# A change to a kernel

A Trainium2 kernel in raw Bass. Each change is traced through the code before it is run; then its result is given, and at the end why.

## The inputs

From the reference program:

~~~python
D_MODEL = 1024
BATCH = 1
SEQ = 256
DEPTH = 2
N_META = 16
EPS = 1e-6
SSD_D_INNER = 2 * D_MODEL
SSD_HEAD_DIM = 64
SSD_HEADS = SSD_D_INNER // SSD_HEAD_DIM
SSD_GROUPS = 8
SSD_HPG = SSD_HEADS // SSD_GROUPS
SSD_STATE = 128
SSD_CONV = 4
SSD_CHUNK = 128
SSD_CONV_DIM = SSD_D_INNER + 2 * SSD_GROUPS * SSD_STATE
SSD_IN_DIM = SSD_D_INNER + SSD_CONV_DIM + SSD_HEADS
MLA_HEADS = 16
MLA_NOPE = 64
MLA_ROPE = 32
MLA_V = 64
MLA_QK = MLA_NOPE + MLA_ROPE
MLA_Q_RANK = 384
MLA_KV_RANK = 256
MLA_IN_DIM = MLA_Q_RANK + MLA_KV_RANK + MLA_ROPE
ROPE_THETA = 10000.0
ATTN_BLOCK = 128
D_FF = 4 * D_MODEL
N_SSD_LAYERS = (DEPTH + 1) // 2
N_MLA_LAYERS = DEPTH // 2
N_MEM = 256
RMS_EPS = 1e-6
N_SUBNORMS = 6
ML_HEADS = 4
ML_QK_DIM = D_MODEL // 2 // ML_HEADS
ML_V_DIM = D_MODEL // ML_HEADS
ML_CHUNK = 64
ML_GATE_CAP = 15.0
ML_IN_WIDTH = 2 * ML_HEADS * ML_QK_DIM + 2 * D_MODEL + 2 * ML_HEADS
SB_HEADS = 16
SB_HEAD_DIM = D_MODEL // SB_HEADS
SB_BLOCK = 128
XA_HEADS = 4
def setup_inputs(seed=0):
    out = dict(first_inputs(seed))
    for name, value in second_inputs(seed + 1).items():
        if name != "x":
            out[name + "_2"] = value
    return out
def setup_inputs(seed=0):
    import zlib
    import numpy as np
    out = dict(_drawn_inputs(seed))
    spreads = {}
    factors = {'ssd_norm': 2.672,
     'mla_q_a_norm': 8.0,
     'mla_kv_a_norm': 8.0,
     'mla_q_norm': 8.0,
     'mla_k_norm': 8.0,
     'mem_norm_gain_2': 28.159,
     'ml_head_gain_2': 51.136,
     'norm_gains_2': 4.818}
    for name, (base, spread) in spreads.items():
        noise = np.random.default_rng([zlib.crc32(name.encode()), seed]).standard_normal(out[name].shape)
        drawn = base * np.exp(spread * noise) if base else spread * noise
        out[name] = __import__('jax').numpy.asarray(drawn.astype(out[name].dtype))
    for name, factor in factors.items():
        out[name] = (out[name] * factor).astype(out[name].dtype)
    return out
~~~

## The kernel

This version passes the check below. Parts that the changes do not touch are left out, as marked.

~~~python
from contextlib import ExitStack
import concourse.bass as bass
from concourse import mybir
ALU = mybir.AluOpType
ACT = mybir.ActivationFunctionType
AX = mybir.AxisListType
F32 = mybir.dt.float32
F32R = mybir.dt.float32r
T1 = 272
T2 = 256
NMETA = 16
TILES = [(0, 16), (16, 128), (144, 128)]
LATENT = (3, 4, 5, 0, 1, 2)
QUART = [(0, 6), (6, 6), (12, 5), (17, 5)]
LOGS = "natural_log_exp_and_others"
EXPS = "exp_and_others"
# ... lines 17 to 23 stand in the diff
               ("qan", 3), ("kvan", 2), ("qn", 1), ("kn", 1), ("kn1", 1), ("memn", 8), ("ng", 96), ("gatb", 1),
               ("hg", 8)]:
    COLS[_n] = (_at, _w)
    _at += _w
NCOL = _at
NFIRST = COLS["ntge"][0]
KC = {
    "dt": 8, "ssd": 8, "ssdo": 8, "up0": 8, "down0": 8, "up1": 8, "down1": 8,
    "mlain": 8, "wqb": 3, "wk": 2, "wv": 8, "mlao": 8,
    "gate": 8, "mlin": 8, "mlo": 8, "sbqkv": 8, "sbo": 8,
    "xq0": 8, "xkv0": 8, "xo0": 8, "xq1": 8, "xkv1": 8, "xo1": 8, "gu0": 8, "gu1": 8,
    "fd0_6": 6, "fd0_5": 5, "fd1_6": 6, "fd1_5": 5,
}
NRAW = 4
NWS = 4
LEAD = 3
LEAD_LO = 2
def make_plan():
    p = [("dt", 0, 0)]
    p += [("ssd", 0, m) for m in range(48)]
    p += [("ssdo", r, m) for r in range(2) for m in range(8)]
    def mlp(l):
        up = [[(f"up{l}", 0, 8 * q + j) for j in range(8)] for q in range(4)]
        down = [[(f"down{l}", q, m) for m in range(8)] for q in range(4)]
        return up[0] + up[1] + down[0] + up[2] + down[1] + up[3] + down[2] + down[3]
    p += mlp(0)
    p += [("mlain", 0, j) for j in LATENT]
    p += [("wk", 0, c) for c in range(8)] + [("wqb", 0, h) for h in range(2)] + [("wv", 0, k) for k in range(2)]
    p += [("wqb", 0, h) for h in range(2, 16)]
    p += [("mlao", 0, m) for m in range(8)]
    p += mlp(1)
    xkv = [[(f"xkv{l}", 0, m) for m in range(16)] for l in range(2)]
    def out(name, fill):
        return [(name, 0, m) for m in range(8)] + fill
    def ffn(l):
        up = [[(f"gu{l}", 0, 2 * (c0 + j) + e) for j in range(n) for e in range(2)] for c0, n in QUART]
        down = [[(f"fd{l}_{n}", q % 2, m) for m in range(8)] for q, (c0, n) in enumerate(QUART)]
        return up[0] + up[1] + down[0] + up[2] + down[1] + up[3] + down[2] + down[3]
    p += [("gate", 0, 0)] + [("mlin", 0, m) for m in range(24)]
    p += xkv[0][0:6] + out("mlo", xkv[0][6:14])
    p += [("xq0", 0, m) for m in range(8)] + xkv[0][14:16] + out("xo0", xkv[1][0:5])
    p += ffn(0) + xkv[1][5:10]
# ... lines 66 to 73 left out
NORMS = {"mix0": ("lnmix", 0, 0, T1), "mlp0": ("lnmlp", 0, 0, T1), "mla": ("lnmix", 1, 0, T1),
         "mlp1": ("lnmlp", 1, NMETA, T2), "ml": ("ng", 0, NMETA, T2), "xa0": ("ng", 2, NMETA, T2),
         "ffn0": ("ng", 4, NMETA, T2), "sb": ("ng", 6, NMETA, T2), "xa1": ("ng", 8, NMETA, T2),
# ... lines 77 to 91 left out
    def then_inc(self, sem, n):
        return self
class Queue:
    def __init__(self, eng):
        self.eng, self.seen, self.i, self.fed, self.tab, self.root = eng, {}, 0, 0, "", None
    def wait_ge(self, sem, n):
        if self.eng is None:
            return
        assert n >= 1, sem.name
        if self.seen.get(sem.name, 0) < n:
            self.seen[sem.name] = n
            self.eng.wait_ge(sem, n)
# ... lines 104 to 108 left out
    def matmul(self, o, l, r, start, stop, skip=False):
        return self.eng.matmul(o, l, r, start=start, stop=stop, skip_group_check=skip) if self.eng else Nothing()
    def transpose(self, o, i, ident):
        return self.eng.transpose(o, i, ident) if self.eng else Nothing()
    def activation(self, o, i, f, scale=1.0, bias=0.0, accum=None):
        if self.eng is None:
            return Nothing()
        if accum is None:
            return self.eng.activation(o, i, f, bias=bias, scale=scale)
        return self.eng.activation(o, i, f, bias=bias, scale=scale, accum_out=accum)
# ... lines 119 to 143 left out
    def mset(self, o, v):
        return self.eng.memset(o, v) if self.eng else Nothing()
    def dma(self, o, i):
        return self.eng.dma_start(o, i) if self.eng else Nothing()
def bc(ap, n):
    return ap.unsqueeze(1).broadcast_to([ap.shape[0], n, ap.shape[1]])
def bl(ap, n):
    return ap.unsqueeze(2).broadcast_to([ap.shape[0], ap.shape[1], n])
def build_program(nc, cpack, xin, memin, W, out):
    with ExitStack() as ctx:
        def sb(name, shape, dt=F32):
            return ctx.enter_context(nc.sbuf_tensor(name, shape, dt))
# ... lines 156 to 158 left out
        def sig(name):
            sigs.append(Sig(sem(name)))
            return sigs[-1]
        cp = sb("cp", [128, NCOL])
        def cc(name, i=0, w=None, p0=0, p1=128):
            a, full = COLS[name]
            return cp[p0:p1, a + i:a + i + (full - i if w is None else w)]
        X = sb("X", [128, 8, T1])
        HNH = sb("HNH", [128, 8, T1], F32R)
        HNL = sb("HNL", [128, 8, T1], F32R)
        ASH = sb("ASH", [128, 16, T1], F32R)
        ASL = sb("ASL", [128, 16, T1], F32R)
        RAW = sb("RAW", [128, NRAW, 1024])
        WH = sb("WH", [128, NWS, 1024], F32R)
        WL = sb("WL", [128, NWS, 1024], F32R)
        SCR = sb("SCR", [128, 16128])
        Rbuf = sb("Rbuf", [128, 6, T1])
        SQ = sb("SQ", [128, 8, T1])
        TMP = sb("TMP", [128, 8, T1])
        MX2 = sb("MX2", [128, 16])
        RM = sb("RM", [128, T2])
# ... lines 180 to 184 left out
        at = [0]
# ... lines 186 to 210 left out
        def act_split(q, i):
            while q.fed < min(i + LEAD + 1, len(PLAN)):
# ... lines 213 to 218 left out
                q.activation(WH[:, j % NWS, 0:n], RAW[:, j % NRAW, 0:n], ACT.Copy).then_inc(*hi(j))
# ... lines 220 to 342 left out
            q.stt(w, w, -0.5 / D, r, ALU.mult, ALU.mult).then_inc(*nw(key, 1))
            q.wait_ge(*nw[key, 1])
            q.stt(r, w, 1.5, r, ALU.add, ALU.mult).then_inc(*rms(key))
        def act_norm(q, key, c, ready, free, d=None):
            gname, gi, t0, T = NORMS[key]
            x = X[:, c, t0:t0 + T]
            q.wait_ge(*ready)
            if free:
                q.wait_ge(*free)
            q.activation(HNH[:, c, 0:T] if d is None else d, x, ACT.Copy, cc(gname, gi * 8 + c, 1)).then_inc(*high(key, c))
            act_square(q, key, c, x, T, ready)
        def dve_norm(q, key, c, h=None, d=None):
            gname, gi, t0, T = NORMS[key]
            if h is None:
                h, d = HNH[:, c, 0:T], HNL[:, c, 0:T]
            q.wait_ge(*high[key, c])
            q.stt(d, X[:, c, t0:t0 + T], cc(gname, gi * 8 + c, 1), h.bitcast(F32), ALU.mult, ALU.subtract).then_inc(*hn(key, c))
        def act_part(q, tag, c, dst, src, free, *ready, scale=1.0):
            for w in ready:
                q.wait_ge(*w)
            if free:
                q.wait_ge(*free)
            q.activation(dst, src, ACT.Copy, scale).then_inc(*ah(tag, c))
        def dve_part(q, tag, c, dst, src, h):
            q.wait_ge(*ah[tag, c])
            q.tt(dst, src, h.bitcast(F32), ALU.subtract).then_inc(*al(tag, c))
        U = carve(2, T1)
        G6 = carve(3, 6, T1)
        YB = carve(2, 2, T1)
        dtT = carve(6, T1)
        dtk = carve(3, 32)
        adk = carve(3, 32)
        acs = carve(3, 32)
        dte = carve(2, 32)
        dec = carve(32)
        aex = carve(1)
        cbm = carve(2, 128)
        xdt = carve(2, 256)
        xdd = carve(2, 256)
        btk = carve(2, 128)
        EE = carve(2, 512)
# ... lines 384 to 391 stand in the diff
        dtd, dta = sig("dt_dve"), sig("dt_act")
        dtp = sig("dt_pe")
        ident, tap, tanh, silu = sig("conv_base"), sig("conv_tap"), sig("tanh"), sig("silu")
        prep_b, prep_a = sig("prep_b"), sig("prep_a")
        cbd, xdtd, xddd, btkd = sig("cb_masked"), sig("xdt"), sig("xdd"), sig("bt")
        cex, cem = sig("c_decay"), sig("c_scaled")
        rel, dexp, weighed = sig("decay_relu"), sig("decay_exp"), sig("weighed")
        yps, sps = sig("y_ps"), sig("state_ps")
        sta0, stv, sta1 = sig("state0"), sig("state1_decayed"), sig("state1")
        ytake, gated, vrow = sig("y_taken"), sig("y_gated"), sig("y_normed")
        def ssd_channel(n):
            g, j = divmod(n, 6)
            return 2 * g + j if j < 2 else (16 + g if j == 2 else 24 + g)
        FIRST = 6
        def ssd_source(n):
            return U[:, n % 2, :] if n < FIRST else bank_of(1 + n)[:, 0:T1]
        def ssd_ready(n):
            return evd[1 + n] if n < FIRST else use[1 + n]
        def ssd_read(n):
            return tap[n, 2] if n % 6 < 4 else silu[n]
        def ssd_cores(n):
            c = [(g, n - 6 * g - 5) for g in range(8) if 1 <= n - 6 * g - 5 <= 13]
            return c[::-1] if n < 48 else c
        def ssd_tile(g, i):
            o, L = TILES[i]
            return o, L, (3 * g + i) % 2
        def before(g, i, n):
            p = 3 * g + i - n
            return divmod(p, 3) if p >= 0 else None
        def pe_dt_core(q, k):
            b = banks[3]
            if k == 0:
                q.wait_ge(*dtd["adt"])
                for i, (o, L) in enumerate(TILES):
                    q.transpose(b[0:L, 64 * i:64 * i + 32], dtT[0:32, 0, o:o + L], cc("ident", 0, 32, 0, 32))
                    t = q.transpose(b[0:L, 64 * i + 32:64 * i + 64], dtT[0:32, 5, o:o + L], cc("ident", 0, 32, 0, 32))
                t.then_inc(*dtp(0))
            else:
                q.wait_ge(*dta["tok"])
                for i, (o, L) in enumerate(TILES):
                    q.matmul(b[0:L, 64 * i:64 * i + 32], cc("tri", 0, L, 0, L), adk[0:L, i, :], True, True)
                    t = q.matmul(b[:, 64 * i + 32:64 * i + 64], cc("ones", 0, 128, 0, L), adk[0:L, i, :], True, True)
                t.then_inc(*dtp(1))
        def pe_prepare(q, g, i):
            o, L, z = ssd_tile(g, i)
            G = G6[:, g % 3]
            b, a = banks[3], banks[4]
            p = before(g, i, 1)
            if p is None:
                q.wait_ge(*dtd["to_end", 1])
                q.wait_ge(*dta["dec"])
            else:
                q.wait_ge(*(btkd[p] if p[1] < 2 else xdtd[p]))
            q.wait_ge(*silu[6 * g + 3])
            q.matmul(b[0:L, 0:L], G[:, 2, o:o + L], G[:, 3, o:o + L], True, True)
            q.transpose(b[0:L, 128:256], G[:, 0, o:o + L], cc("ident"))
            t = q.transpose(b[0:L, 256:384], G[:, 1, o:o + L], cc("ident"))
            if i < 2:
                t = q.transpose(b[0:L, 384:512], G[:, 2, o:o + L], cc("ident"))
# ... lines 451 to 461 stand in the diff
            E4 = EE[:, z, :].rearrange("p (h l) -> p h l", h=4)
            p = before(g, i, 1)
            if p is not None:
                q.wait_ge(*ytake[p])
            q.wait_ge(*weighed[g, i])
            q.wait_ge(*xdtd[g, i])
            if i:
                q.wait_ge(*(sta0[g] if i == 1 else sta1[g]))
                q.wait_ge(*cem[g, i])
            for h in range(4):
                o_ = yb[64 * (h % 2):64 * (h % 2) + 64, 128 * (h // 2):128 * (h // 2) + L]
                t = q.matmul(o_, xdt[0:L, z, 64 * h:64 * h + 64], E4[0:L, h, 0:L], True, i == 0)
                if i:
                    t = q.matmul(o_, STA[:, i - 1, 64 * h:64 * h + 64], CE[:, 128 * h:128 * h + 128], False, True)
            t.then_inc(*yps(g, i))
            if i < 2:
                if i:
                    q.wait_ge(*sta0[g])
                elif g:
                    q.wait_ge(*sta1[g - 1])
                q.wait_ge(*btkd[g, i])
                q.wait_ge(*xddd[g, i])
                q.matmul(sbk[:, 0:256], btk[:, i, :], xdd[:, i, :], True, True).then_inc(*sps(g, i))
        def pe_group_sums(q, key, s, T, free):
            q.wait_ge(*free)
            for c in range(2):
                q.wait_ge(*square[key, c])
                t = q.matmul(SUMS[:, 0:T], cc("ones"), SQ[:, 2 * s + c, 0:T], c == 0, c == 1)
            t.then_inc(*summed(key))
        def pe_ssd_core(q, g, k):
            if k == 1:
                pe_prepare(q, g, 0)
            elif k == 2:
                pe_prepare(q, g, 1)
            elif k == 3:
                pe_apply(q, g, 0)
            elif k == 5:
                pe_apply(q, g, 1)
                pe_prepare(q, g, 2)
            elif k == 7:
                pe_apply(q, g, 2)
            elif k == 11:
# ... lines 504 to 518 left out
                if n in (1, 3):
                    pe_dt_core(q, n // 2)
            ax = as_chunks("ssd", 0, 16, T1)
            for m in range(8):
                for g, k in ssd_cores(48 + m):
                    pe_ssd_core(q, g, k)
                pe_block(q, "ssdo", 0, m, T1, ax[0:8])
            begun = []
            for n in range(56, 61):
                for g, k in ssd_cores(n):
                    pe_ssd_core(q, g, k)
                if n < 59:
                    i = q.block("ssdo", 1, n - 56)
                    pe_bank_free(q, i)
                    q.wait_ge(*lo[i])
                    pe_chunks(q, i, T1, ax[8:16], 0, 6)
                    begun.append(i)
            for m in range(8):
                if m < 3:
                    pe_chunks(q, begun[m], T1, ax[8:16], 6, 8)
                else:
                    pe_block(q, "ssdo", 1, m, T1, ax[8:16])
                pe_feed(q, "mlp0", m, T1, rms["ssd", 7])
        def act_dt(q):
            d = [dtT[0:32, k, :] for k in range(6)]
            q.activation(aex[0:32, :], cc("alog", 0, 1, 0, 32), ACT.Exp).then_inc(*dta("a"))
            q.wait_ge(*evd[0])
            q.activation(d[1], d[0], ACT.Abs, 1.0, cc("dtb", 0, 1, 0, 32)).then_inc(*dta("abs"))
            q.wait_ge(*dta["abs"])
            q.activation(d[1], d[1], ACT.Exp, -1.0).then_inc(*dta("exp"))
            q.wait_ge(*dta["exp"])
            q.activation(d[3], d[1], ACT.Identity, 1.0, cc("one", 0, 1, 0, 32)).then_inc(*dta("1+e"))
            q.activation(d[5], d[0], ACT.Relu, 1.0, cc("dtb", 0, 1, 0, 32)).then_inc(*dta("relu"))
            q.wait_ge(*dta["1+e"])
            q.activation(d[2], d[3], ACT.Ln).then_inc(*dta("ln"))
            q.wait_ge(*dta["ln"])
            q.activation(d[0], d[2], ACT.Exp, -1.0).then_inc(*dta("1/"))
        def act_dt_core(q, k):
            b = banks[3]
            q.wait_ge(*dtp[k])
            if k == 0:
                for i, (o, L) in enumerate(TILES):
# ... lines 561 to 567 stand in the diff
                for i, (o, L) in enumerate(TILES):
                    q.activation(acs[0:L, i, :], b[0:L, 64 * i:64 * i + 32], ACT.Copy).then_inc(*dta("acs", i))
                q.activation(dec[:, :], b[:, 96:128], ACT.Exp).then_inc(*dta("dec"))
                for i in range(2):
# ... lines 572 to 577 stand in the diff
            E4 = EE[:, z, :].rearrange("p (h l) -> p h l", h=4)
            A4 = a[:, :].rearrange("p (h l) -> p h l", h=4)
            if i < 2:
                q.wait_ge(*xdtd[g, i])
                if g:
                    q.wait_ge(*sps[g - 1, i])
                else:
                    q.wait_ge(*spare["btk"])
                q.activation(btk[0:L, i, :], b[0:L, 384:512], ACT.Copy).then_inc(*btkd(g, i))
            q.wait_ge(*prep_a[g, i])
            if i:
                p = (g, 1) if i == 2 else (g - 1, 2)
                if p[0] >= 0:
                    q.wait_ge(*yps[p])
                q.activation(CE[:, :], a[:, :], ACT.Exp).then_inc(*cex(g, i))
            p = before(g, i, 2)
            if p is not None:
                q.wait_ge(*yps[p])
            for h in range(4):
                t = q.activation(E4[0:L, h, 0:L], A4[0:L, h, 0:L], ACT.Relu, -1.0, acs[0:L, i, 4 * g + h:4 * g + h + 1])
            t.then_inc(*rel(g, i))
            q.wait_ge(*rel[g, i])
            q.activation(E4[0:L, :, 0:L], E4[0:L, :, 0:L], ACT.Exp, -1.0).then_inc(*dexp(g, i))
        def act_ssd_core(q, g, k):
            s = g % 2
            key = ("ssd", g)
            if k == 1:
                act_prepare(q, g, 0)
            elif k == 2:
                act_prepare(q, g, 1)
            elif k == 3:
                q.wait_ge(*sps[g, 0])
                if g:
                    q.wait_ge(*yps[g - 1, 1])
                    q.wait_ge(*stv[g - 1])
# ... lines 613 to 619 stand in the diff
            elif k == 11:
                act_table(q, key, row(RG0 + s, T1), T1, 256, vrow[g - 2, 1] if g > 1 else None)
            elif k == 13:
                for c in range(2):
                    act_part(q, "ssd", 2 * g + c, ASH[:, 2 * g + c, 0:T1], TMP[:, 6 + c, 0:T1],
                             use[AT["ssd", 0, FIRST - 1]], vrow[g, c], scale=cc("ssdn", 2 * g + c, 1))
        def act_ssd_item(q, n):
            if n >= 2:
                q.wait_ge(*silu[n - 2])
            q.table(EXPS)
            d = TMP[:, 3 + n % 2, 0:T1]
            if n % 6 < 4:
                q.wait_ge(*tap[n, 2])
                q.activation(d, TMP[:, n % 3, 0:T1], ACT.Tanh).then_inc(*tanh(n))
            else:
                q.wait_ge(*ssd_ready(n))
                q.activation(d, ssd_source(n), ACT.Tanh, 0.5).then_inc(*tanh(n))
        def act_normed(q, c):
            q.wait_ge(*xn[c])
            q.activation(HNH[:, c, 0:T1], SQ[:, c, 0:T1], ACT.Copy, cc("lnmix", c, 1)).then_inc(*nh(c))
        def act_ssd(q):
            q.table(LOGS)
            q.wait_ge(s_cp[0], 16)
            for c in range(8):
                act_norm(q, "mix0", c, (s_x[c // 2], 16), None, ASH[:, 8 + c, 0:T1])
            act_split(q, -LEAD)
            act_table(q, "mix0", row(RST, T1), T1, 1024)
            act_block(q, "dt", 0, 0, T1)
            act_dt(q)
            for n in range(48):
                act_block(q, "ssd", 0, n, T1)
                if n % 6 < 4:
                    ch = ssd_channel(n)
                    q.wait_ge(*halved["b"])
                    q.wait_ge(*ssd_ready(n))
                    if n >= 3:
                        q.wait_ge(*silu[n - 3])
                    q.activation(TMP[:, n % 3, 0:T1], ssd_source(n), ACT.Identity, cc("convw", 96 + ch, 1),
                                 cc("convb", ch, 1)).then_inc(*ident(n))
                if n < 4:
                    act_normed(q, 2 * n)
                    act_normed(q, 2 * n + 1)
# ... lines 662 to 697 left out
        def dve_dt_core(q, k):
            b = banks[3]
            if k == 0:
                q.wait_ge(*dtd["adt"])
                for i, (o, L) in enumerate(TILES):
                    q.scan(dtT[0:32, 3, o:o + L], cc("ones", 0, L, 0, 32), dtT[0:32, 5, o:o + L], 0.0, ALU.mult,
                           ALU.add).then_inc(*acd("scanned", i))
            else:
# ... lines 706 to 711 left out
                q.wait_ge(*aca["high"])
                q.tt(ACS[32:64, :], dtT[0:32, 3, :], ACS[0:32, :].bitcast(F32), ALU.subtract).then_inc(*acd("low"))
# ... lines 714 to 738 left out
            o, L, z = ssd_tile(g, i)
            E4 = EE[:, z, :].rearrange("p (h l) -> p h l", h=4)
            q.wait_ge(*dexp[g, i])
            q.wait_ge(*cbd[g, i])
            q.tt(E4[0:L, :, 0:L], E4[0:L, :, 0:L], bc(cbm[0:L, z, 0:L], 4), ALU.mult).then_inc(*weighed(g, i))
        def dve_take(q, g, i):
            o, L, z = ssd_tile(g, i)
            G, y = G6[:, g % 3], YB[:, g % 2]
            if i == 1:
                q.wait_ge(*sta0[g])
                q.wait_ge(*dta["dec"])
                if g:
                    q.wait_ge(*yps[g - 1, 2])
                q.tt(STA[:, 1, :].rearrange("p (h d) -> p h d", h=4), STA[:, 0, :].rearrange("p (h d) -> p h d", h=4),
                     bl(dec[:, 4 * g:4 * g + 4], 64), ALU.mult).then_inc(*stv(g))
                q.wait_ge(*stv[g])
                q.wait_ge(*sps[g, 1])
                q.tt(STA[:, 1, :], STA[:, 1, :], banks[6][:, 0:256], ALU.add).then_inc(*sta1(g))
            q.wait_ge(*yps[g, i])
            q.wait_ge(*silu[6 * g + 1])
            if g > 1:
                q.wait_ge(*vrow[g - 2, 1])
            for c in range(2):
                t = q.stt(y[:, c, o:o + L], G[:, c, o:o + L], cc("ssdd", 2 * g + c, 1),
                          banks[5][:, 128 * c:128 * c + L], ALU.mult, ALU.add)
            t.then_inc(*ytake(g, i))
        def dve_ssd_core(q, g, k):
            s = g % 2
            key = ("ssd", g)
            y = YB[:, s]
            if k == 1:
                dve_prepare(q, g, 0)
            elif k == 2:
                dve_weigh(q, g, 0)
                dve_prepare(q, g, 1)
            elif k == 3:
                dve_weigh(q, g, 1)
                dve_take(q, g, 0)
            elif k == 5:
                dve_prepare(q, g, 2)
                dve_take(q, g, 1)
            elif k == 6:
# ... lines 781 to 786 stand in the diff
            elif k == 12:
                dve_newton(q, key, row(RG0 + s, T1), SUMS[:, 0:T1], 256, rough[key])
            elif k == 13:
                q.wait_ge(*rms[key])
                if g:
                    q.wait_ge(*al["ssd", 2 * g - 1])
                for c in range(2):
                    q.tt(TMP[:, 6 + c, 0:T1], y[:, c, :], row(RG0 + s, T1), ALU.mult).then_inc(*vrow(g, c))
                for c in range(2):
                    q.wait_ge(*ah["ssd", 2 * g + c])
                    q.stt(ASL[:, 2 * g + c, 0:T1], TMP[:, 6 + c, 0:T1], cc("ssdn", 2 * g + c, 1),
                          ASH[:, 2 * g + c, 0:T1].bitcast(F32), ALU.mult, ALU.subtract).then_inc(*al("ssd", 2 * g + c))
        def dve_silu(q, n):
            q.wait_ge(*tanh[n])
            if n >= 18:
                q.wait_ge(*gated[n // 6 - 3])
            v = TMP[:, n % 3, 0:T1] if n % 6 < 4 else ssd_source(n)
            q.stt(G6[:, n // 6 % 3, n % 6, :], TMP[:, 3 + n % 2, 0:T1], 1.0, v, ALU.add, ALU.mult).then_inc(*silu(n))
        def dve_taps(q, n):
            if n % 6 < 4:
                q.wait_ge(*ident[n])
                for k in range(3):
                    if k:
                        q.wait_ge(*tap[n, k - 1])
                    v = TMP[:, n % 3, 3 - k:T1]
                    q.stt(v, ssd_source(n)[:, 0:T1 - 3 + k], cc("convw", 32 * k + ssd_channel(n), 1), v, ALU.mult,
                          ALU.add).then_inc(*tap(n, k))
        def dve_normed(q, c):
            q.wait_ge(*rms["mix0"])
            q.wait_ge(*summed["mix0"])
            q.tt(SQ[:, c, 0:T1], X[:, c, 0:T1], row(RST, T1), ALU.mult).then_inc(*xn(c))
        def dve_normed_low(q, c):
            q.wait_ge(*nh[c])
            q.stt(HNL[:, c, 0:T1], SQ[:, c, 0:T1], cc("lnmix", c, 1), HNH[:, c, 0:T1].bitcast(F32), ALU.mult,
                  ALU.subtract).then_inc(*nl(c))
        def dve_x(q, name, r, m, ready):
            i, b = dve_block(q, name, r, m, T1)
            q.wait_ge(*use[i])
            if ready:
                q.wait_ge(*ready)
            q.tt(X[:, m, 0:T1], X[:, m, 0:T1], b, ALU.add).then_inc(*evd(i))
        def dve_ssd(q):
            for c in range(8):
                dve_norm(q, "mix0", c, ASH[:, 8 + c, 0:T1], ASL[:, 8 + c, 0:T1])
            dve_split(q, -LEAD_LO)
            dve_newton(q, "mix0", row(RST, T1), SUMS[:, 0:T1], 1024, rough["mix0"])
            i, b = dve_block(q, "dt", 0, 0, T1)
            dve_split(q, 3 - LEAD_LO)
            dve_dt(q, b)
            for n in range(48):
                i, b = dve_block(q, "ssd", 0, n, T1)
                if n < FIRST:
                    q.wait_ge(*use[i])
                    if n >= 2:
                        q.wait_ge(*ssd_read(n - 2))
                    q.tt(U[:, n % 2, :], b, row(RST, T1), ALU.mult).then_inc(*evd(i))
                if n < 4:
                    dve_normed(q, 2 * n)
                    dve_normed(q, 2 * n + 1)
                if n >= 2:
                    dve_silu(q, n - 2)
                if n >= 1:
                    dve_taps(q, n - 1)
                if n < 4:
                    dve_normed_low(q, 2 * n)
                    dve_normed_low(q, 2 * n + 1)
                for g, k in ssd_cores(n):
                    dve_ssd_core(q, g, k)
                if n in (1, 3):
                    dve_dt_core(q, n // 2)
            dve_silu(q, 46)
            dve_silu(q, 47)
            for m in range(8):
                for g, k in ssd_cores(48 + m):
                    dve_ssd_core(q, g, k)
                dve_x(q, "ssdo", 0, m, (s_x[m // 2], 16))
            dve_split(q, AT["ssdo", 0, 7] + 1)
            for n in range(56, 61):
                for g, k in ssd_cores(n):
                    dve_ssd_core(q, g, k)
            for m in range(8):
                dve_x(q, "ssdo", 1, m, evd[AT["ssdo", 0, m]])
                if m:
                    dve_norm(q, "mlp0", m - 1)
        def pool_ssd(q):
# ... lines 872 to 877 stand in the diff
                for g, k in ssd_cores(n):
                    if k in (2, 5):
                        i = 1 if k == 2 else 2
                        o, L = TILES[i]
                        C4 = CE[:, :].rearrange("p (h l) -> p h l", h=4)
                        q.wait_ge(*cex[g, i])
                        q.tt(C4, C4, bc(G6[:, g % 3, 3, o:o + L], 4), ALU.mult).then_inc(*cem(g, i))
            for m in range(8):
                pool_pair(q, "mlp0", m, T1)
        r2 = sig("r_squared")
        sqr = sig("relu_squared")
        xadd = sig("x_added")
        MT = (T1, T2)
        def up_free(l, q4):
            if q4 > 1:
                return use[AT[f"down{l}", q4 - 2, 7]]
            return use[AT["ssdo", 1, 7]] if l == 0 else use[AT["mlao", 0, 7]]
        def mlp_order():
            return [("up", 0), ("up", 1), ("down", 0), ("up", 2), ("down", 1), ("up", 3), ("down", 2), ("down", 3)]
        def pe_mlp(q, l, nxt):
            key = f"mlp{l}"
            xs = hn_chunks(key)
            for kind, q4 in mlp_order():
                for m in range(8):
                    if kind == "up":
                        pe_block(q, f"up{l}", 0, 8 * q4 + m, MT[l], xs)
                        if q4 == 0 and m == 0:
                            pe_rest(q, key, MT[l])
                    else:
                        pe_block(q, f"down{l}", q4, m, MT[l], as_chunks(("up", l, q4), q4 % 2 * 8, 8, MT[l]))
                        if q4 == 3:
                            pe_feed(q, nxt, m, NORMS[nxt][3], rms[key])
        def act_mlp(q, l, nxt):
            key, T = f"mlp{l}", MT[l]
            for kind, q4 in mlp_order():
                if kind == "down" and q4 == 3:
                    q.table(LOGS)
                for m in range(8):
                    if kind == "up":
                        n, c = 8 * q4 + m, q4 % 2 * 8 + m
                        i, b = act_block(q, f"up{l}", 0, n, T)
# ... lines 919 to 977 left out
        at[0] = 0
# ... lines 979 to 991 left out
        RKP = sb("RKP", [128, T1], F32R)
        RSEL = sb("RSEL", [128, 16], F32R)
        LMH = sb("LMH", [128, 2, 32], F32R)
        LML = sb("LML", [128, 2, 32], F32R)
        SQM = sb("SQM", [128, 2, 128])
        IDR = sb("IDR", [128, 128], F32R)
        CMR = sb("CMR", [128, 128], F32R)
# ... lines 999 to 1107 left out
        def pe_key_root(q, h):
            if h:
                q.wait_ge(*kw[h - 1])
            else:
                q.wait_ge(*eva[AT["wk", 0, 7]])
                q.wait_ge(*rkd["low"])
            q.matmul(banks[2][:, 0:T1], RSEL[:, h:h + 1].broadcast_to([128, 128]), RKP[:, :], True, True).then_inc(*bk(h))
# ... lines 1115 to 1239 left out
        def act_lat(q, j):
            act_part(q, "lat", j, ASH[:, j, 0:T1], ql[:, j, :], use[AT["down0", 2, 7]], evd[AT["mlain", 0, j]],
                     scale=cc("qan", j, 1) if j < 3 else cc("kvan", j - 3, 1))
            if j > 2:
                m = ql[:, j, 0:16].unsqueeze(1).broadcast_to([128, 2, 16])
                act_part(q, "meta", j - 3, LMH[:, j - 3, :].rearrange("p (a b) -> p a b", b=16), m, None,
                         scale=cc("kvan", j - 3, 1))
                q.activation(SQM[:, j - 3, :].rearrange("p (a b) -> p a b", b=16),
                             ql[:, j, 0:16].unsqueeze(1).broadcast_to([128, 8, 16]), ACT.Square)
# ... lines 1249 to 1273 left out
        def act_transposed(q, p):
# ... lines 1275 to 1277 left out
            q.activation(PT1[:, p % 2, :], banks[5][:, :], ACT.Copy).then_inc(*pt1(p))
        def act_transposed_rest(q, p):
# ... lines 1280 to 1282 left out
            q.activation(PT2[:, p % 2, 0:256], banks[6][:, 0:256], ACT.Copy)
            q.wait_ge(*cleared["PT2"])
            q.activation(PT2[0:32, p % 2, 256:512], banks[6][0:32, 256:512], ACT.Copy).then_inc(*pt2(p))
# ... lines 1286 to 1293 left out
        def act_mla(q):
            q.table(LOGS)
            q.activation(IDR[:, :], cc("ident"), ACT.Copy).then_inc(*maskr("ident"))
            q.activation(CMR[:, :], cc("cmask"), ACT.Copy).then_inc(*maskr("mask"))
            q.activation(RSEL[:, :], cc("rsel"), ACT.Copy).then_inc(*maskr("selectors"))
# ... lines 1299 to 1310 left out
            for c in range(8):
# ... lines 1312 to 1315 left out
                q.activation(Kt[0:64, 2 * c + 1, :], b[64:128, :], ACT.Copy)
# ... lines 1317 to 1329 left out
            q.activation(RKP[0:16, :], RK[0:16, 1, :], ACT.Copy).then_inc(*rka("high"))
# ... lines 1331 to 1360 left out
        def dve_low_lat(q, j):
# ... lines 1362 to 1364 left out
            if j > 2:
                q.wait_ge(*ah["meta", j - 3])
                q.stt(LML[:, j - 3, :].rearrange("p (a b) -> p a b", b=16),
                      ql[:, j, 0:16].unsqueeze(1).broadcast_to([128, 2, 16]), cc("kvan", j - 3, 1),
# ... lines 1369 to 1449 left out
        def dve_mla(q):
# ... lines 1451 to 1497 left out
            q.tt(RKP[32:48, :], RK[0:16, 1, :], RKP[0:16, :].bitcast(F32), ALU.subtract).then_inc(*rkd("low"))
# ... lines 1499 to 1538 left out
        def pool_mla(q):
            q.mset(RKP[:, :].bitcast(F32), 0.0).then_inc(*rkz(0))
            q.mset(vmt, 0.0).then_inc(*cleared("vmt"))
            q.mset(PT2[:, :, 256:512], 0.0).then_inc(*cleared("PT2"))
# ... lines 1543 to 1558 left out
        at[0] = 0
# ... lines 1560 to 1568 left out
        NEXT = {"mlo": "xa0", "xo0": "ffn0", "fd0": "sb", "sbo": "xa1", "xo1": "ffn1", "fd1": None}
        GAIN = {"mlo": 1, "xo0": 3, "fd0": 5, "sbo": 7, "xo1": 9, "fd1": 11}
        HNFREE = {"xa0": ("mlin", 0, 23), "ffn0": ("xq0", 0, 7), "sb": ("gu0", 0, 43), "xa1": ("sbqkv", 0, 23),
                  "ffn1": ("xq1", 0, 7)}
        LAST = {"ml": ("down1", 3, 7), "xa0": ("mlin", 0, 23), "ffn0": ("xq0", 0, 7), "sb": ("fd0_5", 1, 7),
# ... lines 1574 to 1631 left out
        def act_fill_end(q, kind, l, m):
            if kind == "k":
# ... lines 1634 to 1637 left out
                q.activation(KM[:, m, :], bank_of(i)[:, 0:T2], ACT.Copy).then_inc(*eva(i))
# ... lines 1639 to 1643 left out
            for t in range(2):
                q.activation(VM[:, t, 256 * m:256 * m + 256], bank_of(i + t)[:, 0:256], ACT.Copy).then_inc(*eva(i + t))
# ... lines 1646 to 1771 left out
        at[0] = base
# ... lines 1773 to 1800 left out
        def pe_ml_core(q, h, k):
            s = h % 2
            E = E3[:, s, :]
            if k == 0:
                sel = cc("ident", h, 1).broadcast_to([128, 128])
# ... lines 1806 to 1903 left out
        def act_mlstm(q):
            act_block(q, "gate", 0, 0, T2)
            act_table(q, "ml", row(RST, T2), T2, 1024, r2[1])
            for n in range(24):
# ... lines 1908 to 1915 left out
                if j == 3:
# ... lines 1917 to 1921 left out
                    for t in range(2):
                        q.activation(vtk2[:, h % 2, t, :], bank_of(i - 1 + t)[:, 0:256], ACT.Copy,
# ... lines 1924 to 2044 left out
        def pool_mlstm(q):
# ... lines 2046 to 2056 left out
            q.mset(gt[:, 4:6, :], 0.0).then_inc(*gzero(0))
# ... lines 2058 to 2065 left out
        at[0] = base
# ... lines 2067 to 2138 left out
        def act_xa_core(q, l, h, k):
# ... lines 2140 to 2148 left out
            elif k == 1:
# ... lines 2150 to 2152 left out
                q.activation(PX[:, s].rearrange("p j q -> p (j q)"), banks[5][:, :], ACT.Copy).then_inc(*xp(l, h))
# ... lines 2154 to 2344 left out
        at[0] = base
# ... lines 2346 to 2356 left out
        def pe_sb_core(q, c, k):
# ... lines 2358 to 2381 left out
            else:
                if c:
                    q.wait_ge(*al["sb", c - 1])
# ... lines 2385 to 2392 left out
        def pe_sb(q):
            xs = hn_chunks("sb")
            for n in range(24):
                pe_block(q, "sbqkv", 0, n, T2, xs)
                if n == 0:
                    pe_rest(q, "sb", T2)
# ... lines 2399 to 2405 left out
            pe_post(q, "sbo", as_chunks("sb", 0, 8, T2), rms["sb"])
            pe_post_norm(q, "sbo")
        def act_sb_core(q, c, k):
# ... lines 2409 to 2425 left out
            else:
                act_part(q, "sb", c, ASH[:, c, 0:T2], banks[6][:, 0:T2], use[AT["fd0_5", 0, 7]], sbo[c, 1])
        def act_sb(q):
            q.table(LOGS)
            for n in range(24):
                act_block(q, "sbqkv", 0, n, T2)
                if n == 0:
                    act_table(q, "sb", row(RST, T2), T2, 1024, evd[AT[LAST["sb"]]])
# ... lines 2434 to 2444 left out
        def dve_sb_core(q, c, k):
# ... lines 2446 to 2461 left out
            else:
                dve_part(q, "sb", c, ASL[:, c, 0:T2], banks[6][:, 0:T2], ASH[:, c, 0:T2])
        def dve_sb(q):
            R = row(RST, T2)
            dve_norm(q, "sb", 7)
            for n in range(24):
# ... lines 2468 to 2470 left out
                if n == 0:
                    dve_newton(q, "sb", R, SUMS[:, 0:T2], 1024, rough["sb"])
                    q.wait_ge(*rms["sb"])
# ... lines 2474 to 2586 left out
def kernel(**inputs):
# ... lines 2588 to 2595 left out
    def padded(w, m, at=0):
        o = np.zeros((w.shape[0], m), np.float32)
# ... lines 2598 to 2607 left out
    arr["ssd"] = lay(np.concatenate(cols, 1), 1, 8)
# ... lines 2609 to 2614 left out
    arr["mlain"] = lay(np.concatenate([wm[:, 0:640], np.zeros((1024, 64), np.float32), kp, kp[:, 16:32],
                                       kp[:, 0:16]], 1), 1, 8)
    wq = f["mla_w_q_b"][0].reshape(384, 16, 96)
    arr["wqb"] = lay(np.concatenate([wq, wq[:, :, 80:96], wq[:, :, 64:80]], 2).reshape(384, 2048), 1, 3)
# ... lines 2619 to 2623 left out
    gw = np.zeros((1024, 128), np.float32)
# ... lines 2625 to 2631 left out
    arr["mlin"] = lay(np.concatenate(cols, 1), 1, 8)
# ... lines 2633 to 2639 left out
    for l in range(2):
# ... lines 2641 to 2643 left out
        arr[f"xkv{l}"] = np.concatenate([lay(kv[:, 0:1024], 1, 8), vv], 1)
# ... lines 2645 to 2650 left out
    C = np.zeros((128, NCOL), np.float32)
    def put(name, a, i=0, p0=0):
        c = COLS[name][0] + i
        C[p0:p0 + a.shape[0], c:c + a.shape[1]] = a
    def colm(v):
        return v.reshape(-1, 128).T
    j = np.arange(128)
    put("eps", np.full((128, 1), 1e-6, np.float32))
    put("one", np.ones((128, 1), np.float32))
    put("ident", np.eye(128, dtype=np.float32))
    le = (j[:, None] <= j[None, :]).astype(np.float32)
    lt = (j[:, None] < j[None, :]).astype(np.float32)
    put("tri", le)
    put("ntge", -(j[:, None] >= j[None, :]).astype(np.float32))
    put("nones", -np.ones((128, 128), np.float32))
    put("ones", np.ones((128, 128), np.float32))
    one = np.ones((128, 128), np.float32)
    put("m384", np.concatenate([le, one, le], 1))
    put("s384", np.concatenate([lt, one, lt], 1))
    neg = np.where(lt > 0, 0.0, -1e30).astype(np.float32)
    put("n384", np.concatenate([neg, 0 * one, neg], 1))
    put("cmask", np.where(j[None, :] <= j[:, None], 0.0, -1e30).astype(np.float32))
    sel = np.zeros((128, 142), np.float32)
    sel[0:64, 14] = 1.0
    sel[64:128, 15] = 1.0
    put("sel2", sel)
    bdm = np.zeros((128, 128), np.float32)
    bdm[0:16, 0:64] = 1.0
    bdm[16:32, 64:128] = 1.0
    put("bdm", bdm)
    rsel = np.zeros((128, 16), np.float32)
    rsel[0:16] = np.eye(16)
    rsel[32:48] = np.eye(16)
    put("rsel", rsel)
    put("i384", np.full((128, 1), 1.0 / 384, np.float32))
    put("i256", np.full((128, 1), 1.0 / 256, np.float32))
    inv = (1.0 / (np.float32(10000.0) ** (np.arange(0, 32, 2, dtype=np.float32) / np.float32(32)))).astype(np.float32)
    ang = (np.arange(T1, dtype=np.float32)[:, None] * inv[None, :]).astype(np.float32)
    put("cs", np.concatenate([np.ones((64, T1), np.float32), np.cos(ang).T, np.cos(ang).T, -np.sin(ang).T,
                              np.sin(ang).T], 0))
    put("onerow", np.ones((128, 256), np.float32))
    for l in range(2):
        put("lnmix", colm(f["ln_mix"][l]), 8 * l)
        put("lnmlp", colm(f["ln_mlp"][l]), 8 * l)
        for i in range(6):
            put("ng", colm(f["norm_gains_2"][l, i]), 8 * (6 * l + i))
    for k in range(4):
# ... lines 2698 to 2704 stand in the diff
    put("ssdd", np.broadcast_to(d[:, 1][None, :], (64, 16)), 0, 64)
    put("ssdn", colm(f["ssd_norm"][0]))
    put("qan", colm(f["mla_q_a_norm"][0]))
    put("kvan", colm(f["mla_kv_a_norm"][0]))
    swap = list(range(96)) + list(range(80, 96)) + list(range(64, 80))
    put("qn", f["mla_q_norm"][0][swap][:, None])
    put("kn", f["mla_k_norm"][0][swap][:, None])
    put("kn1", np.concatenate([f["mla_k_norm"][0][0:64], np.ones(64, np.float32)])[:, None])
    put("memn", colm(f["mem_norm_gain_2"]))
    put("gatb", f["ml_b_gate_2"][0][0:4, None])
    put("gatb", f["ml_b_gate_2"][0][4:8, None], 0, 32)
    put("hg", colm(f["ml_head_gain_2"][0]))
    def feat(a):
        return np.ascontiguousarray(a.T.reshape(8, 128, a.shape[0]).transpose(1, 0, 2))
    x_all = feat(np.concatenate([f["meta_tokens"], f["x"][0]], 0))
    mem = feat(f["mem_2"][0])
    nc = bacc.Bacc("TRN2", target_bir_lowering=False, num_devices=1, dynamic_dma_scratch_size=1024)
    arrays = {"in_cpack": C, "in_x": x_all, "in_mem": mem}
    for n, a in arr.items():
        arrays["in_w_" + n] = a
    ap = {n: nc.dram_tensor(n, list(a.shape), mybir.dt.float32, kind="ExternalInput").ap() for n, a in arrays.items()}
    out = nc.dram_tensor("out_0", [128, 8, T2], mybir.dt.float32, kind="ExternalOutput").ap()
    W = {n: ap["in_w_" + n] for n in arr}
    build_program(nc, ap["in_cpack"], ap["in_x"], ap["in_mem"], W, out)
    r = run_kernel(nc, [arrays], core_ids=[0])
    o = r.results[0]["out_0"]
    return np.ascontiguousarray(o.transpose(2, 1, 0).reshape(1, T2, 1024))
~~~

## The check

Each version is built for the chip and then run in the instruction-level simulator with its race detector on. The run must end, and the outputs must be finite and agree with the reference within bounds. A version can fail by a data race, a semaphore race, a deadlock, NaN or inf, wrong values, a read of memory that it has not written, or a refusal by the build. The simulator fills memory that was never written with NaN and refuses most reads of bytes that still belong to an earlier tile. The race detector takes semaphore waits and drains, with what follows from them, as order. Queue order serves between TensorE's matmuls and transposes, except in the row-tile case below; on another engine it does not order a compute instruction's write after an earlier compute instruction's read, whatever the distance. It also counts as data races, when nothing orders them, two engines on one PSUM bank and 32-partition quadrant, reads included; two matmuls from different row tiles of one tiling mode into one bank and quadrant; and two Pool instructions in which different Q7 cores both read or both write the same 16 partitions, the cores being counted from each operand's start partition. A wait on an engine's compute instruction covers its earlier compute instructions. Most reads of SBUF or PSUM bytes last written under another tensor's name are refused, padding included.

## Change 1, to the kernel above

~~~diff
--- before.py
+++ after.py
@@ -17,7 +17,7 @@
 COLS = {}
 _at = 0
 for _n, _w in [("eps", 1), ("one", 1), ("lnmix", 16), ("ones", 128), ("ident", 128), ("tri", 128), ("convw", 128),
-               ("convb", 32), ("dtb", 1), ("dsel", 32), ("alog", 1), ("ssdd", 16), ("ssdn", 16), ("lnmlp", 16),
+               ("convb", 32), ("dtb", 1), ("dsel", 12), ("alog", 1), ("ssdd", 16), ("ssdn", 16), ("lnmlp", 16),
                ("ntge", 128), ("nones", 128),
                ("m384", 384), ("s384", 384), ("n384", 384), ("cmask", 128), ("sel2", 142), ("bdm", 128),
                ("i384", 1), ("i256", 1), ("rsel", 16), ("cs", 272), ("onerow", 256),
@@ -384,8 +384,10 @@
         CE = carve(512)
         STA = carve(2, 256)
         ACS = sb("ACS", [64, T1], F32R)
-        DSEL = sb("DSEL", [64, 32], F32R)
+        DSEL = sb("DSEL", [128, 8], F32R)
+        HROW = sb("HROW", [128, 4, T1], F32R)
         halved = sig("conv_halved")
+        hclear = sig("head_rows_cleared")
         spare = sig("spare_state_rows")
         xn, nh, nl = sig("x_normed"), sig("xn_high"), sig("xn_low")
         acd, aca = sig("decay_rows_dve"), sig("decay_rows_act")
@@ -451,11 +453,10 @@
             t.then_inc(*prep_b(g, i))
             if p is not None:
                 q.wait_ge(*rel[p])
-            q.wait_ge(*acd["low"])
-            for h in range(4):
-                t = q.matmul(a[:, 128 * h:128 * h + L], DSEL[:, 4 * g + h:4 * g + h + 1].broadcast_to([64, 128]),
-                             ACS[:, o:o + L], True, True)
-            t.then_inc(*prep_a(g, i))
+            q.wait_ge(*aca["rows"])
+            q.wait_ge(*hclear[0])
+            q.matmul(a[:, :].rearrange("p (h l) -> p h l", h=4)[:, :, 0:L], DSEL[:, g:g + 1].broadcast_to([128, 128]),
+                     HROW[:, :, o:o + L], True, True).then_inc(*prep_a(g, i))
         def pe_apply(q, g, i):
             o, L, z = ssd_tile(g, i)
             yb, sbk = banks[5], banks[6]
@@ -561,7 +562,7 @@
                     q.activation(adk[0:L, i, :], b[0:L, 64 * i + 32:64 * i + 64], ACT.Copy)
                     t = q.activation(dtk[0:L, i, :], b[0:L, 64 * i:64 * i + 32], ACT.Copy)
                 t.then_inc(*dta("tok"))
-                q.activation(DSEL[:, :], cc("dsel", 0, 32, 0, 64), ACT.Copy).then_inc(*aca("selectors"))
+                q.activation(DSEL[:, :], cc("dsel", 0, 8), ACT.Copy).then_inc(*aca("selectors"))
                 q.wait_ge(*acd["scanned", 2])
                 q.activation(ACS[0:32, :], dtT[0:32, 3, :], ACT.Copy).then_inc(*aca("high"))
             else:
@@ -572,6 +573,10 @@
                     L = TILES[i][1]
                     q.wait_ge(*dtd["to_end", i])
                     q.activation(dte[0:L, i, :], dte[0:L, i, :], ACT.Exp).then_inc(*dta("dte", i))
+                q.wait_ge(*acd["low"])
+                for h in range(4):
+                    t = q.activation(HROW[0:64, h, :], ACS[:, :].bitcast(F32), ACT.Copy, cc("dsel", 8 + h, 1, 0, 64))
+                t.then_inc(*aca("rows"))
         def act_prepare(q, g, i):
             o, L, z = ssd_tile(g, i)
             b, a = banks[3], banks[4]
@@ -613,7 +618,7 @@
                 q.activation(STA[:, 0, :], banks[6][:, 0:256], ACT.Copy).then_inc(*sta0(g))
             elif k == 5:
                 act_prepare(q, g, 2)
-            elif k == 9:
+            elif k == 10:
                 for c in range(2):
                     q.wait_ge(*gated[g])
                     q.activation(SQ[:, 2 * s + c, 0:T1], YB[:, s, c, :], ACT.Square).then_inc(*square(key, c))
@@ -781,6 +786,7 @@
                 dve_weigh(q, g, 2)
             elif k == 8:
                 dve_take(q, g, 2)
+            elif k == 9:
                 q.wait_ge(*ytake[g, 2])
                 q.wait_ge(*silu[6 * g + 5])
                 q.stt(y[:, :, :], y[:, :, :], 0.5, G6[:, g % 3, 4:6, :], ALU.mult, ALU.mult).then_inc(*gated(g))
@@ -872,6 +878,7 @@
             q.wait_ge(s_cp[0], 16)
             q.ts(cc("convw"), cc("convw"), 0.5, ALU.mult).then_inc(*halved("w"))
             q.ts(cc("convb"), cc("convb"), 0.5, ALU.mult).then_inc(*halved("b"))
+            q.mset(HROW[64:128, :, :].bitcast(F32), 0.0).then_inc(*hclear(0))
             q.mset(btk[:, 0, :], 0.0).then_inc(*spare("btk"))
             q.mset(xdd[:, 0, :], 0.0).then_inc(*spare("xdd"))
             for n in range(61):
@@ -2698,7 +2705,9 @@
         put("convw", colm(f["ssd_conv_w"][0, k]), 32 * k)
     put("convb", colm(f["ssd_conv_b"][0]))
     put("dtb", f["ssd_dt_bias"][0][:, None])
-    put("dsel", np.concatenate([np.eye(32, dtype=np.float32)] * 2, 0))
+    head = np.arange(64) % 32
+    put("dsel", (head[:, None] // 4 == np.arange(8)[None, :]).astype(np.float32))
+    put("dsel", (head[:, None] % 4 == np.arange(4)[None, :]).astype(np.float32), 8)
     put("alog", f["ssd_a_log"][0][:, None])
     d = f["ssd_d"][0].reshape(16, 2)
     put("ssdd", np.broadcast_to(d[:, 0][None, :], (64, 16)), 0, 0)
~~~

### Trace

1. The hunks, in order.
- COLS: "dsel" shrinks from 32 to 12 columns; later offsets in `cp` move down by 20.
- Allocations: `DSEL` becomes [128, 8] F32R; new `HROW` [128, 4, 272] F32R; new signal `hclear`.
- `pe_prepare`: four K=64 matmuls into `banks[4]` become one K=128 matmul on `DSEL` and `HROW`; the wait on `acd["low"]` gives way to `aca["rows"]` and `hclear[0]`.
- `act_dt_core` k=0: `DSEL` is copied from 8 columns on 128 partitions.
- `act_dt_core` k=1: four activations write `HROW[0:64, h, :]` from `ACS`, then raise `aca("rows")`.
- `act_ssd_core`: the Square step moves from k=9 to k=10.
- `dve_ssd_core`: the gating `stt` moves from k=8 to k=9.
- `pool_ssd`: a memset of `HROW[64:128]`, raising `hclear(0)`.
- Host: two new "dsel" tables.

2. Constants. `put("dsel", ...)` writes rows 0..63: columns 0..7 hold `head//4 == g`, columns 8..11 hold `head%4 == h`. Rows 64..127 stay 0 from `np.zeros`. Width 8+4 = 12 matches COLS. `cc("dsel", 0, 8)` is [128, 8], the shape of `DSEL`. `cc("dsel", 8 + h, 1, 0, 64)` is [64, 1]. `NFIRST` comes from COLS and moves with it; "dsel" lies before "ntge" as before. The offsets are consistent.

3. Values. `HROW[p, h, t] = ACS[p, t] * (head[p]%4 == h)` for p < 64, zero above. The matmul gives `a[m, h, l] = sum_p DSEL[p, g] * HROW[p, h, o+l]`. For g=0, h=1 the rows are p=1 and p=33. For g=3, h=2 they are p=14 and 46; for g=7, h=3, p=31 and 63. Each is high plus low of head 4g+h, the rows the old selector picked. Scaling by 1 or 0 is exact. The read covers t up to 144+128 = 272, all written. Rows 64..127 are zero in both operands, so no NaN enters.

4. Matmul shape. Output for i=0: [128, 4, 16] with step 128 between heads; for i=1, 2: [128, 4, 128] = 512 columns. The Trainium skill, "PSUM — Partial Sum Buffer", allows one matmul output of at most 512 fp32 columns in one bank, and says a strided output sets bits only on its own columns. With start and stop True it overwrites. The moving operand has 64 or 512 elements per partition, partitions on dim 0. Whether an F32R matmul limits 3-D patterns, the Trainium skill does not say; that question stays open.

5. Order on `HROW`. Writers: ScalarE on partitions 0..63, Pool on 64..127, disjoint bytes, each written once. TensorE waits on `aca["rows"]`, raised by the last of the four activations and so covering the earlier three, and on `hclear[0]`. The activations read `ACS[32:64]` after `q.wait_ge(*acd["low"])`. `ACS[0:32]` was written by ScalarE with `aca("high")`; VectorE waits on `aca["high"]` before raising "low", so that read is ordered through the chain. `DSEL` is written on ScalarE before "rows", and the wait on "rows" covers it. The removed `acd["low"]` wait is implied by "rows".

6. Pool neighbours. Do the new memset and its neighbours share 16 partitions across different cores? The check counts cores from each operand's start partition. `HROW[64:128]` starts at 64, so core 0 is counted on partitions 64..79. The next line, `q.mset(btk[:, 0, :], 0.0)`, starts at 0 and has core 4 on 64..79. Both write; no wait lies between them. A race needs memory in common, though: `HROW` is its own `sb` tensor, `btk` and `xdd` are carved from elsewhere, and `cp` holds "convb". No other Pool instruction in the printed lines touches `HROW`. The rule as worded names partitions; read as a rule on shared bytes it does not fire, and this remains a residual risk.

7. Deadlock around "rows". ScalarE's k=1 core waits `dtp[1]`, `dtd["to_end", i]`, then `acd["low"]`. The first `pe_prepare` runs at n=6 (g=0, k=1), after `pe_dt_core(q, 1)` at n=3. VectorE raises "low" in `dve_dt_core` at n=3, needing `aca["high"]` from ScalarE's k=0 core, and `dta["dec"]` and `dta["acs", i]`, which ScalarE's k=1 core raises before it waits for "low". No cycle appears. The lines between are left out.

8. Gating at k=9. For group g it runs at n = 6g+14: n=14, 38 (g=4), 56 (g=7). It reads `G6[:, g % 3, 4:6]`. Who overwrites slot g%3? `dve_silu(6g+18)` at trip n=6g+20, behind `gated[n // 6 - 3]`; the gate is emitted six trips earlier. `y` is next written by `dve_take(g+2)` behind `vrow[g, 1]`. For g=7, n=56 falls in `range(56, 61)` on VectorE, which calls `dve_ssd_core`. `dve_take(g, 2)` stays at k=8 and the gate keeps its `ytake[g, 2]` wait. Closed by those waits.

9. Square at k=10, n = 6g+15. It waits `gated[g]` from trip 6g+14. `pe_group_sums` waits `square[key, c]` at k=11 (body left out), ScalarE's table follows at k=11, Newton at k=12. At n=6g+15 group g+1 is at k=4, which has no ScalarE step, so nothing on that queue is blocked crosswise. The write to `SQ[:, 2s+c]` comes one trip later, so earlier readers (`dve_normed_low` at n<4, sums of g-2) are no less ordered. For g=7, n=57; ScalarE's loop over those trips is left out. At that trip later `SQ` users for "mlp0" still follow. At n=6g+14 VectorE runs g+1's k=3 before g's gate for n<48; k=3 needs `dexp` and `yps` of g+1, none of which depend on `gated[g]`.

10. Did the gate at k=8 supply an order now lost? ScalarE at k=9 used to wait `gated[g]`, implying `ytake[g, 2]`, before later work. `banks[5]` is guarded on TensorE by `ytake[p]`; `EE` by `yps[p]`; `CE` by `yps`; `banks[4]` by `rel[p]`, raised after the `CE` Exp. ScalarE never touches `banks[5]` in the printed SSD lines. Each of these has its own wait.

11. Space per partition in bytes. `cp`: NCOL = 16+32+... summed as 1+1+16+128·4+32+1+12+1+48 = 624; 256+1152+128+142+128 = 1806; 2+16+272+256 = 546; tail 121; total 3097 columns = 12388. X, HNH, HNL 26112; ASH, ASL 34816; RAW, WH, WL 49152; SCR 64512; Rbuf 6528; SQ, TMP 17408; MX2, RM 1088; ACS 1088; DSEL 32; HROW 4352; RKP 1088, RSEL 64, LMH and LML 512, SQM 1024, IDR and CMR 1024. Sum: 221188. The limit is about 228,200 with a 1024 scratch; about 7,000 remain. Lines 180 to 184 and 979 to 991 are left out and may allocate more. Net growth is 4352 − 96 − 80 = 4176. One more semaphore is taken; the total cannot be formed.

12. Weighing. No certain fault was found. Possible ones, in order: a build refusal from unseen allocations, the semaphore count or the 3-D F32R operand; then the Pool core rule of step 6. The riskiest new access is the matmul's read of `HROW`, closed by `q.wait_ge(*aca["rows"])` and `q.wait_ge(*hclear[0])`. The version is expected to pass.

Verdict before the run: it passes the check (chance of passing: 66 in 100).

### Result

The version failed with a data race.

~~~text
RaceCondition: Serialization hazard (Pool instruction with Q7 core 4 writing SBUF partitions 64-79 then Pool instruction with Q7 core 0 writing SBUF partitions 64-79): the earlier instruction is Pool instruction #7 and engine Pool is only synchronized with Pool instructions through #4 when the current instruction issues; two Q7 cores both reading, or both writing, the same 16 SBUF partitions at the same time can corrupt data and hang the Pool engine (seen on trn2 hardware). Make the Pool engine wait for the earlier instruction's completion before it issues the current one.
Earlier instruction:
I-23159 :  PL TensorScalarPtr out=[dt.float32@cp_set+530:[[3097, 128], [1, 32]]] in=[dt.float32@cp_set+530:[[3097, 128], [1, 32]], 0.5] op0=AluOpType.mult reverse0=False op1=AluOpType.bypass reverse1=False apply_transpose=False is_tensor_scalar_addr=False is_scalar_tensor_tensor=False is_tensor_tensor_scan=False negate_second_output=False  update:S[conv_halved]++1
Current instruction:
I-23160 :  PL Memset out=[dt.float32@HROW_set+69632:[[1088, 64], [1, 1088]]] mode=Const constant=0  update:S[head_rows_cleared]++1
~~~

## Trying a fix

Step 6 met this rule but wrongly required shared bytes. The `convb` scaling (#7, core 4) and the `HROW` memset (core 0) both write partitions 64-79, unwaited; `btk` would be the next pair. A memset from partition 0 aligns cores for both, provided ScalarE then waits on `hclear[0]`.

~~~diff
--- before.py
+++ after.py
@@ -575,4 +575,5 @@
                     q.activation(dte[0:L, i, :], dte[0:L, i, :], ACT.Exp).then_inc(*dta("dte", i))
                 q.wait_ge(*acd["low"])
+                q.wait_ge(*hclear[0])
                 for h in range(4):
                     t = q.activation(HROW[0:64, h, :], ACS[:, :].bitcast(F32), ACT.Copy, cc("dsel", 8 + h, 1, 0, 64))
@@ -879,5 +880,5 @@
             q.ts(cc("convw"), cc("convw"), 0.5, ALU.mult).then_inc(*halved("w"))
             q.ts(cc("convb"), cc("convb"), 0.5, ALU.mult).then_inc(*halved("b"))
-            q.mset(HROW[64:128, :, :].bitcast(F32), 0.0).then_inc(*hclear(0))
+            q.mset(HROW[:, :, :].bitcast(F32), 0.0).then_inc(*hclear(0))
             q.mset(btk[:, 0, :], 0.0).then_inc(*spare("btk"))
             q.mset(xdd[:, 0, :], 0.0).then_inc(*spare("xdd"))
~~~

Every Pool operand around the memset now starts at partition 0, so each core keeps its own 16 partitions. The new overlap on `HROW[0:64]` is ordered, since ScalarE waits on `hclear[0]` before its four writes. Pool raises it directly after `halved`, so no cycle appears. No space or semaphore is added. A fault hidden until now may remain, in the 3-D F32R operand or the moved gating steps; both look sound in the printed lines. Chance of passing: 85 in 100.

The patched version passed the check.

The run confirms that the aligned memset and the ScalarE wait pass together; neither was run alone, nor was the patched version run on a chip. The patch cures the fault. It gives up the disjoint writes: ScalarE's four `HROW` activations now wait for the Pool memset. TensorE's `q.wait_ge(*hclear[0])` is now implied by its wait on `aca["rows"]`. No other printed line of the change needs mending.

## Why change 1 failed

The deciding rule comes from the message and the check's wording: two Pool instructions with no completion wait or drain between them race where different Q7 cores both read, or both write, the same 16 partitions, even in different tensors. Before the change, the Pool lines printed there all started at partition 0, so each group of 16 kept one core and no wait between them was needed. The message reports corruption and hangs on trn2.

The trace in hindsight. Step 6 counted the cores and noted the missing wait, then stated: "A race needs memory in common, though". That was assumed. The check's wording for Pool pairs names "the same 16 partitions" and no common bytes, so the fault was certain on every schedule. It belonged above the build risks in step 12, whose "No certain fault was found" and expectation of a pass were false with it.

Step 6 also ran the count only for the later neighbour. The earlier one, `q.ts(cc("convb"), ...)`, spans partitions 0 to 127 through the defaults `p0=0, p1=128` of `cc`, and it forms the pair met first.

In step 11 the 3097 columns match the message, and the space sum recounts to 221188. The build risks of step 12 (space, semaphore count, 3-D F32R operand) stand unchanged in the patched version and were not faults.

To carry over. When an operand of an added Pool instruction starts at a different partition from those of the Pool instructions before or after it, count the cores from each operand's start partition. Where different cores both read, or both write, one group of 16 partitions, look for a completion wait or a drain between the two instructions, adjacent or not, or start the operand where the others start. The check compares groups of 16 partitions, so different tensors do not close the question.
